# Start-up of the modulation product: splitting first-quarter weight tiles between the Vector and Tensor engines, and the order of the first projection units around it

A Trainium2 kernel in raw Bass, reviewed for correctness before it was run.

## The reference

~~~python
import jax, jax.numpy as jnp
from jax import lax
import numpy as np
import math
D_MODEL = 2048
BATCH = 1
SEQ = 256
DEPTH = 1
GMLP_WIDTH = 1024
GMLP_GROUPS = 8
GMLP_GROUP_DIM = GMLP_WIDTH // GMLP_GROUPS
CHUNK = 128
ATTN_HEADS = 8
HEAD_DIM = 128
ATTN_WIDTH = ATTN_HEADS * HEAD_DIM
Q_LORA_RANK = 512
IDX_HEADS = 16
IDX_HEAD_DIM = 64
IDX_ROPE_DIM = 32
INDEX_TOPK = 256
QUERY_BLOCK = 128
ROPE_THETA = 10000.0
FFN_HIDDEN = -(-8 * D_MODEL // (3 * 256)) * 256
N_MOD = 6
NORM_EPS = 1e-6
COL_UV = 0
COL_QLAT = COL_UV + 2 * GMLP_WIDTH
COL_K = COL_QLAT + Q_LORA_RANK
COL_V = COL_K + ATTN_WIDTH
COL_KIDX = COL_V + ATTN_WIDTH
COL_IDXW = COL_KIDX + IDX_HEAD_DIM
COL_GATE = COL_IDXW + IDX_HEADS
IN_COLS = COL_GATE + 2 * D_MODEL
def rms_norm(x, g):
    xf = x.astype(jnp.float32)
    y = xf * lax.rsqrt(jnp.mean(xf * xf, axis=-1, keepdims=True) + NORM_EPS)
    return (y * g.astype(jnp.float32)).astype(x.dtype)
def layer_norm(x, g, b):
    xf = x.astype(jnp.float32)
    mu = jnp.mean(xf, axis=-1, keepdims=True)
    xc = xf - mu
    var = jnp.mean(xc * xc, axis=-1, keepdims=True)
    return (xc * lax.rsqrt(var + NORM_EPS) * g.astype(jnp.float32) + b.astype(jnp.float32)).astype(x.dtype)
def rope_tables(seq, dim):
    inv = 1.0 / (ROPE_THETA ** (jnp.arange(0, dim, 2, dtype=jnp.float32) / dim))
    ang = jnp.arange(seq, dtype=jnp.float32)[:, None] * inv[None, :]
    return jnp.cos(ang), jnp.sin(ang)
def apply_rope(x, cos, sin):
    xf = x.astype(jnp.float32)
    half = xf.shape[-1] // 2
    x1, x2 = xf[..., :half], xf[..., half:]
    c = cos[None, :, None, :]
    s = sin[None, :, None, :]
    return jnp.concatenate([x1 * c - x2 * s, x2 * c + x1 * s], axis=-1).astype(x.dtype)
def apply_partial_rope(x, cos, sin):
    return jnp.concatenate([apply_rope(x[..., :IDX_ROPE_DIM], cos, sin), x[..., IDX_ROPE_DIM:]], axis=-1)
def gmlp_spatial_gating(uv, ln_g, ln_b, w_s, b_s):
    B, S, _ = uv.shape
    z = jax.nn.gelu(uv)
    u, v = z[..., :GMLP_WIDTH], z[..., GMLP_WIDTH:]
    v = layer_norm(v, ln_g, ln_b)
    v = v.reshape(B, S // CHUNK, CHUNK, GMLP_GROUPS, GMLP_GROUP_DIM)
    causal = jnp.tril(jnp.ones((CHUNK, CHUNK), dtype=bool))
    w = jnp.where(causal[None], w_s, 0).astype(v.dtype)
    sv = jnp.einsum('gts,bcsgd->bctgd', w, v) + b_s.T.astype(v.dtype)[None, None, :, :, None]
    return u * sv.reshape(B, S, GMLP_WIDTH)
def dsa_attention(q, k, v, q_idx, k_idx, idx_w):
    B, S, H, Dh = q.shape
    topk = min(INDEX_TOPK, S // 4)
    n_blocks = S // QUERY_BLOCK
    key_pos = jnp.arange(S)
    scale = HEAD_DIM ** -0.5
    gather = jax.vmap(lambda kk, ii: kk[ii])
    def one_block(i):
        t0 = i * QUERY_BLOCK
        qb = lax.dynamic_slice_in_dim(q, t0, QUERY_BLOCK, axis=1)
        qib = lax.dynamic_slice_in_dim(q_idx, t0, QUERY_BLOCK, axis=1)
        wb = lax.dynamic_slice_in_dim(idx_w, t0, QUERY_BLOCK, axis=1)
        q_pos = t0 + jnp.arange(QUERY_BLOCK)
        causal = key_pos[None, :] <= q_pos[:, None]
        logits = jnp.einsum('bqhd,bsd->bqhs', qib, k_idx).astype(jnp.float32)
        score = jnp.einsum('bqhs,bqh->bqs', jax.nn.relu(logits), wb.astype(jnp.float32))
        score = jnp.where(causal[None], score, -jnp.inf)
        _, sel = lax.top_k(score, topk)
        valid = sel <= q_pos[None, :, None]
        k_sel = gather(k, sel)
        v_sel = gather(v, sel)
        att = jnp.einsum('bqhd,bqkhd->bhqk', qb, k_sel).astype(jnp.float32) * scale
        att = jnp.where(valid[:, None], att, -jnp.inf)
        p = jax.nn.softmax(att, axis=-1).astype(v.dtype)
        return jnp.einsum('bhqk,bqkhd->bqhd', p, v_sel)
    out = lax.map(one_block, jnp.arange(n_blocks))
    return out.transpose(1, 0, 2, 3, 4).reshape(B, S, H * Dh)
def first_inputs(seed: int = 0) -> dict:
    key = jax.random.key(seed)
    ks = iter(jax.random.split(key, 32))
    f32 = jnp.float32
    def nrm(shape, scale):
        return jax.random.normal(next(ks), shape, f32) * scale
    def gain(shape):
        return 1.0 + 0.1 * jax.random.normal(next(ks), shape, f32)
    L = DEPTH
    return {
        "x": nrm((BATCH, SEQ, D_MODEL), 1.0),
        "c": nrm((BATCH, D_MODEL), 1.0),
        "w_mod": nrm((L, D_MODEL, N_MOD * D_MODEL), 0.5 * D_MODEL ** -0.5),
        "b_mod": nrm((L, N_MOD * D_MODEL), 0.01),
        "g_pre_mix": gain((L, D_MODEL)),
        "g_post_mix": gain((L, D_MODEL)),
        "w_in": nrm((L, D_MODEL, IN_COLS), D_MODEL ** -0.5),
        "gmlp_ln_g": gain((L, GMLP_WIDTH)),
        "gmlp_ln_b": nrm((L, GMLP_WIDTH), 0.02),
        "gmlp_w_s": nrm((L, GMLP_GROUPS, CHUNK, CHUNK), CHUNK ** -0.5),
        "gmlp_b_s": gain((L, GMLP_GROUPS, CHUNK)),
        "q_lat_norm_g": gain((L, Q_LORA_RANK)),
        "w_q_up": nrm((L, Q_LORA_RANK, ATTN_WIDTH), Q_LORA_RANK ** -0.5),
        "w_qidx_up": nrm((L, Q_LORA_RANK, IDX_HEADS * IDX_HEAD_DIM), Q_LORA_RANK ** -0.5),
        "kidx_ln_g": gain((L, IDX_HEAD_DIM)),
        "kidx_ln_b": nrm((L, IDX_HEAD_DIM), 0.02),
        "w_proj_a": nrm((L, GMLP_WIDTH, D_MODEL), GMLP_WIDTH ** -0.5),
        "w_proj_b": nrm((L, ATTN_WIDTH, D_MODEL), ATTN_WIDTH ** -0.5),
        "w_out": nrm((L, D_MODEL, D_MODEL), D_MODEL ** -0.5),
        "g_pre_ffn": gain((L, D_MODEL)),
        "g_post_ffn": gain((L, D_MODEL)),
        "w_ffn_gate": nrm((L, D_MODEL, FFN_HIDDEN), D_MODEL ** -0.5),
        "w_ffn_up": nrm((L, D_MODEL, FFN_HIDDEN), D_MODEL ** -0.5),
        "w_ffn_down": nrm((L, FFN_HIDDEN, D_MODEL), FFN_HIDDEN ** -0.5),
    }
def first_block(x, c, w_mod, b_mod, g_pre_mix, g_post_mix, w_in, gmlp_ln_g, gmlp_ln_b, gmlp_w_s, gmlp_b_s,
              q_lat_norm_g, w_q_up, w_qidx_up, kidx_ln_g, kidx_ln_b, w_proj_a, w_proj_b, w_out,
              g_pre_ffn, g_post_ffn, w_ffn_gate, w_ffn_up, w_ffn_down):
    B, S, D = x.shape
    cos_a, sin_a = rope_tables(S, HEAD_DIM)
    cos_i, sin_i = rope_tables(S, IDX_ROPE_DIM)
    idx_w_scale = (IDX_HEADS ** -0.5) * (IDX_HEAD_DIM ** -0.5)
    for l in range(DEPTH):
        mod = (c @ w_mod[l] + b_mod[l]).reshape(B, N_MOD, D)
        shift_m, scale_m, gate_m = mod[:, 0, None], mod[:, 1, None], mod[:, 2, None]
        shift_f, scale_f, gate_f = mod[:, 3, None], mod[:, 4, None], mod[:, 5, None]
        h = rms_norm(x, g_pre_mix[l]) * (1 + scale_m) + shift_m
        proj = h @ w_in[l]
        y_a = gmlp_spatial_gating(proj[..., COL_UV:COL_QLAT], gmlp_ln_g[l], gmlp_ln_b[l],
                                  gmlp_w_s[l], gmlp_b_s[l])
        q_lat = rms_norm(proj[..., COL_QLAT:COL_K], q_lat_norm_g[l])
        q = apply_rope((q_lat @ w_q_up[l]).reshape(B, S, ATTN_HEADS, HEAD_DIM), cos_a, sin_a)
        k = apply_rope(proj[..., COL_K:COL_V].reshape(B, S, ATTN_HEADS, HEAD_DIM), cos_a, sin_a)
        v = proj[..., COL_V:COL_KIDX].reshape(B, S, ATTN_HEADS, HEAD_DIM)
        q_idx = apply_partial_rope((q_lat @ w_qidx_up[l]).reshape(B, S, IDX_HEADS, IDX_HEAD_DIM), cos_i, sin_i)
        k_idx = layer_norm(proj[..., COL_KIDX:COL_IDXW], kidx_ln_g[l], kidx_ln_b[l])
        k_idx = apply_partial_rope(k_idx[:, :, None, :], cos_i, sin_i)[:, :, 0, :]
        idx_w = proj[..., COL_IDXW:COL_GATE] * idx_w_scale
        y_b = dsa_attention(q, k, v, q_idx, k_idx, idx_w)
        gates = jax.nn.sigmoid(proj[..., COL_GATE:])
        merged = gates[..., :D] * (y_a @ w_proj_a[l]) + gates[..., D:] * (y_b @ w_proj_b[l])
        mix_out = merged @ w_out[l]
        x = x + gate_m * rms_norm(mix_out, g_post_mix[l])
        h2 = rms_norm(x, g_pre_ffn[l]) * (1 + scale_f) + shift_f
        f = (jax.nn.silu(h2 @ w_ffn_gate[l]) * (h2 @ w_ffn_up[l])) @ w_ffn_down[l]
        x = x + gate_f * rms_norm(f, g_post_ffn[l])
    return x
DEPTH_2 = 2
N_A_LAYERS = DEPTH_2 // 2
N_B_LAYERS = DEPTH_2 - N_A_LAYERS
RMS_EPS = 1e-6
E_A = D_MODEL
POOL_WINDOWS = (2, 4, 8, 16)
N_POOL_GROUPS = len(POOL_WINDOWS)
POOL_GROUP_DIM = E_A // N_POOL_GROUPS
HEADS_PER_GROUP = D_MODEL // HEAD_DIM
DILATED_PAIRS = ((128, 1), (512, 4), (2048, 16))
N_DIL_GROUPS = len(DILATED_PAIRS)
E_B = HEADS_PER_GROUP * HEAD_DIM
NEG_INF = -1e30
def rmsnorm(x, g):
    xf = x.astype(jnp.float32)
    inv = lax.rsqrt(jnp.mean(xf * xf, axis=-1, keepdims=True) + RMS_EPS)
    return (xf * inv).astype(x.dtype) * g
def rope_tables_2(seq):
    inv_freq = 1.0 / (ROPE_THETA ** (jnp.arange(0, HEAD_DIM, 2, dtype=jnp.float32) / HEAD_DIM))
    ang = jnp.arange(seq, dtype=jnp.float32)[:, None] * inv_freq[None, :]
    return jnp.cos(ang), jnp.sin(ang)
def apply_rope_2(t, cos, sin):
    tf = t.astype(jnp.float32)
    t1, t2 = tf[..., : HEAD_DIM // 2], tf[..., HEAD_DIM // 2:]
    c, s = cos[None, :, None, :], sin[None, :, None, :]
    return jnp.concatenate([t1 * c - t2 * s, t2 * c + t1 * s], axis=-1).astype(t.dtype)
def multiscale_causal_pool(u):
    b, s, _ = u.shape
    u4 = u.reshape(b, s, N_POOL_GROUPS, POOL_GROUP_DIM)
    csum = jnp.cumsum(u4.astype(jnp.float32), axis=1)
    csum = jnp.concatenate([jnp.zeros_like(csum[:, :1]), csum], axis=1)
    win = jnp.asarray(POOL_WINDOWS, dtype=jnp.int32)
    t1 = jnp.arange(1, s + 1, dtype=jnp.int32)[:, None]
    lower = jnp.maximum(t1 - win[None, :], 0)
    c_lo = csum[:, lower, jnp.arange(N_POOL_GROUPS)[None, :], :]
    count = jnp.minimum(t1, win[None, :]).astype(jnp.float32)
    mean = (csum[:, 1:] - c_lo) / count[None, :, :, None]
    return (mean - u4.astype(jnp.float32)).astype(u.dtype)
def dilated_window_attention(q, k, v, window, dilation):
    b, s, h, hd = q.shape
    d = dilation
    nb = window // dilation
    m = s // d
    nblk = -(-m // nb)
    m_pad = nblk * nb
    def residues(t):
        return t.reshape(b, m, d, h, hd).transpose(0, 2, 3, 1, 4)
    qr, kr, vr = residues(q), residues(k), residues(v)
    qb = jnp.pad(qr, ((0, 0), (0, 0), (0, 0), (0, m_pad - m), (0, 0))).reshape(b, d, h, nblk, nb, hd)
    kv_pad = ((0, 0), (0, 0), (0, 0), (nb, m_pad - m), (0, 0))
    kp = jnp.pad(kr, kv_pad).reshape(b, d, h, nblk + 1, nb, hd)
    vp = jnp.pad(vr, kv_pad).reshape(b, d, h, nblk + 1, nb, hd)
    kb = jnp.concatenate([kp[:, :, :, :-1], kp[:, :, :, 1:]], axis=4)
    vb = jnp.concatenate([vp[:, :, :, :-1], vp[:, :, :, 1:]], axis=4)
    scores = jnp.einsum('bdhnqc,bdhnkc->bdhnqk', qb, kb).astype(jnp.float32) * (1.0 / math.sqrt(hd))
    r_idx = jnp.arange(nb)[:, None]
    c_idx = jnp.arange(2 * nb)[None, :]
    band = (c_idx >= r_idx) & (c_idx <= r_idx + nb)
    blk = jnp.arange(nblk)[:, None, None]
    mask = band[None] & (blk * nb + c_idx[None] >= nb)
    scores = jnp.where(mask[None, None, None], scores, NEG_INF)
    lse = jax.nn.logsumexp(scores, axis=-1)
    p = jnp.exp(scores - lse[..., None]).astype(v.dtype)
    out = jnp.einsum('bdhnqk,bdhnkc->bdhnqc', p, vb)
    out = out.reshape(b, d, h, m_pad, hd)[:, :, :, :m]
    lse = lse.reshape(b, d, h, m_pad)[:, :, :, :m]
    out = out.transpose(0, 3, 1, 2, 4).reshape(b, s, h, hd)
    lse = lse.transpose(0, 3, 1, 2).reshape(b, s, h)
    return out, lse
def second_inputs(seed: int = 0) -> dict:
    key = jax.random.key(seed)
    ks = jax.random.split(key, 13)
    f32 = jnp.float32
    x = jax.random.normal(ks[0], (BATCH, SEQ, D_MODEL), f32)
    norm_a = 1.0 + 0.1 * jax.random.normal(ks[1], (N_A_LAYERS, D_MODEL), f32)
    w_in_a = jax.random.normal(ks[2], (N_A_LAYERS, D_MODEL, 2 * E_A), f32) * D_MODEL ** -0.5
    w_grp_a = jax.random.normal(ks[3], (N_A_LAYERS, N_POOL_GROUPS, POOL_GROUP_DIM, POOL_GROUP_DIM), f32) * POOL_GROUP_DIM ** -0.5
    scale_a = 1.0 + 0.1 * jax.random.normal(ks[4], (N_A_LAYERS, E_A), f32)
    w_out_a = jax.random.normal(ks[5], (N_A_LAYERS, E_A, D_MODEL), f32) * E_A ** -0.5
    norm_kv = 1.0 + 0.1 * jax.random.normal(ks[6], (D_MODEL,), f32)
    w_k = jax.random.normal(ks[7], (D_MODEL, E_B), f32) * D_MODEL ** -0.5
    w_v = jax.random.normal(ks[8], (D_MODEL, E_B), f32) * D_MODEL ** -0.5
    norm_b = 1.0 + 0.1 * jax.random.normal(ks[9], (N_B_LAYERS, D_MODEL), f32)
    w_in_b = jax.random.normal(ks[10], (N_B_LAYERS, D_MODEL, N_DIL_GROUPS * E_B + E_B), f32) * D_MODEL ** -0.5
    w_out_b = jax.random.normal(ks[11], (N_B_LAYERS, E_B, D_MODEL), f32) * E_B ** -0.5
    norm_f = 1.0 + 0.1 * jax.random.normal(ks[12], (D_MODEL,), f32)
    return {"x": x, "norm_a": norm_a, "w_in_a": w_in_a, "w_grp_a": w_grp_a, "scale_a": scale_a,
            "w_out_a": w_out_a, "norm_kv": norm_kv, "w_k": w_k, "w_v": w_v, "norm_b": norm_b,
            "w_in_b": w_in_b, "w_out_b": w_out_b, "norm_f": norm_f}
def second_block(x, norm_a, w_in_a, w_grp_a, scale_a, w_out_a, norm_kv, w_k, w_v, norm_b, w_in_b, w_out_b, norm_f):
    b, s, _ = x.shape
    cos, sin = rope_tables_2(s)
    k_shared = None
    v_shared = None
    for layer in range(DEPTH_2):
        if layer < N_A_LAYERS:
            i = layer
            hdn = rmsnorm(x, norm_a[i])
            proj = hdn @ w_in_a[i]
            u, gate = proj[..., :E_A], proj[..., E_A:]
            pooled = multiscale_causal_pool(u)
            y = jnp.einsum('bsgc,gcd->bsgd', pooled, w_grp_a[i]).reshape(b, s, E_A) * scale_a[i]
            x = x + (y * jax.nn.silu(gate)) @ w_out_a[i]
            if layer == N_A_LAYERS - 1:
                kv_in = rmsnorm(x, norm_kv)
                k_shared = apply_rope_2((kv_in @ w_k).reshape(b, s, HEADS_PER_GROUP, HEAD_DIM), cos, sin)
                v_shared = (kv_in @ w_v).reshape(b, s, HEADS_PER_GROUP, HEAD_DIM)
        else:
            i = layer - N_A_LAYERS
            hdn = rmsnorm(x, norm_b[i])
            proj = hdn @ w_in_b[i]
            q_all = proj[..., : N_DIL_GROUPS * E_B].reshape(b, s, N_DIL_GROUPS, HEADS_PER_GROUP, HEAD_DIM)
            gate = proj[..., N_DIL_GROUPS * E_B:]
            outs = []
            lses = []
            for g, (window, dilation) in enumerate(DILATED_PAIRS):
                q = apply_rope_2(q_all[:, :, g], cos, sin)
                o_g, lse_g = dilated_window_attention(q, k_shared, v_shared, window, dilation)
                outs.append(o_g)
                lses.append(lse_g)
            alpha = jax.nn.softmax(jnp.stack(lses, axis=0), axis=0)
            merged = jnp.sum(alpha[..., None].astype(x.dtype) * jnp.stack(outs, axis=0), axis=0)
            merged = merged.reshape(b, s, E_B)
            x = x + (merged * jax.nn.silu(gate)) @ w_out_b[i]
    return rmsnorm(x, norm_f)
def setup_inputs(seed=0):
    out = dict(first_inputs(seed))
    for name, value in second_inputs(seed + 1).items():
        if name != "x":
            out[name + "_2"] = value
    return out
def reference(
    x, c, w_mod, b_mod, g_pre_mix, g_post_mix, w_in, gmlp_ln_g, gmlp_ln_b, gmlp_w_s, gmlp_b_s,
    q_lat_norm_g, w_q_up, w_qidx_up, kidx_ln_g, kidx_ln_b, w_proj_a, w_proj_b, w_out, g_pre_ffn,
    g_post_ffn, w_ffn_gate, w_ffn_up, w_ffn_down, norm_a_2, w_in_a_2, w_grp_a_2, scale_a_2,
    w_out_a_2, norm_kv_2, w_k_2, w_v_2, norm_b_2, w_in_b_2, w_out_b_2, norm_f_2,
):
    x = first_block(
        x, c, w_mod, b_mod, g_pre_mix, g_post_mix, w_in, gmlp_ln_g, gmlp_ln_b, gmlp_w_s,
        gmlp_b_s, q_lat_norm_g, w_q_up, w_qidx_up, kidx_ln_g, kidx_ln_b, w_proj_a, w_proj_b,
        w_out, g_pre_ffn, g_post_ffn, w_ffn_gate, w_ffn_up, w_ffn_down,
    )
    return second_block(
        x, norm_a_2, w_in_a_2, w_grp_a_2, scale_a_2, w_out_a_2, norm_kv_2, w_k_2, w_v_2,
        norm_b_2, w_in_b_2, w_out_b_2, norm_f_2,
    )
_drawn_inputs = setup_inputs
def setup_inputs(seed=0):
    import zlib
    import numpy as np
    out = dict(_drawn_inputs(seed))
    spreads = {}
    factors = {'gmlp_ln_b': 8.0, 'kidx_ln_b': 5.438, 'norm_kv_2': 3.58, 'norm_b_2': 3.432}
    for name, (base, spread) in spreads.items():
        noise = np.random.default_rng([zlib.crc32(name.encode()), seed]).standard_normal(out[name].shape)
        drawn = base * np.exp(spread * noise) if base else spread * noise
        out[name] = __import__('jax').numpy.asarray(drawn.astype(out[name].dtype))
    for name, factor in factors.items():
        out[name] = (out[name] * factor).astype(out[name].dtype)
    return out
~~~

## The kernel before

This version passed the check below.

Parts that the change does not touch are left out, as marked.

~~~python
from contextlib import ExitStack, contextmanager
import numpy as np
import concourse.bass as bass
from concourse import mybir
F32 = mybir.dt.float32
F32R = mybir.dt.float32r
BF16 = mybir.dt.bfloat16
ALU = mybir.AluOpType
ACT = mybir.ActivationFunctionType
AX_X = mybir.AxisListType.X
P = 128
TT = 2
T = TT * P
D = 2048
KD = D // P
N = 512
UNIT = 1024
RING = 4
GW = 1024
HEADS1, HEADS2, HD = 8, 16, 128
QLAT = 512
IH, IDIM, IROPE = 16, 64, 32
TOPK = 64
FFN = 5632
FT = FFN // N
FK = FFN // P
NG = 3
WINDOWS = (2, 4, 8, 16)
HN = NG * HD
EPS = 1e-6
SCALE = HD ** -0.5
IDX_SCALE = IH ** -0.5 * IDIM ** -0.5
BIG = 1e30
TAKEN = -3e38
START_BLOCKS = 8
LATE_BLOCKS = 16
FM, FM_COLS = {}, 0
for _name, _cols in (("c", KD), ("b_mod", 96), ("g_pre_mix", KD), ("g_post_mix", KD), ("qlat_g", 4),
                     ("g_pre_ffn", KD), ("g_post_ffn", KD), ("norm_a", KD), ("scale_a", KD),
                     ("norm_kv", KD), ("norm_b", KD), ("b_s", 8)):
    FM[_name] = FM_COLS
    FM_COLS += _cols
GATE_M, SCALE_F, SHIFT_F, GATE_F = (4 * (START_BLOCKS + 4 * i) for i in range(4))
A_UNITS = 4 * 19 + 8 + 8 * 8 + 4 * 8 + 4 * 8 + FT * 16 + 4 * (FK // 2) + 4 * 20 + 3 * 32
Q_HEADS = 4
Q_TILES = HEADS2 // Q_HEADS * NG
B_UNITS = Q_TILES * 8
C_UNITS = 64
QUARTERS = 4
START_UNITS = QUARTERS * KD
SUMS = QUARTERS + 1
START_PE = (5, 8)
FIRST_UNITS = 3
HALF_TILES = KD // 2
def start_used(m):
    return m - sum(tile < m for tile in START_PE)
START_USED = start_used(START_UNITS)
BASE_COLS = 64
PHASE = 19
PARTS = 8
PHASE3 = (QUARTERS - 1) * PHASE
(LATENT3, KIDX3, K3, V3, K3B, V3B, QI3, UV3, QI3B, UV3B, Q3, UU3, Q3B, UU3B, GATES0) = (
    PHASE3 + i for i in (0, 2, 3, 5, 7, 9, 11, 13, 15, 17, 19, 21, 23, 25, 27))
MERGE0, OUT0, FFN0 = GATES0 + 64, GATES0 + 96, GATES0 + 128
LOGITS0 = UV3B
SPATIAL0 = GATES0 + 15
HEAD_AT = [GATES0 + 23 + 4 * head for head in range(HEADS1)]
TURN0 = GATES0 + 57
assert HEAD_AT[-1] + 5 < TURN0
FFN_MOD = 9
def spaced(first, units, n):
    return [first + i * units // n for i in range(n)]
LATE = spaced(GATES0 + 20, 44, 44) + spaced(MERGE0, 32, 30) + spaced(OUT0, 24, 22) + spaced(FFN0 + 8, 128, 32)
LATE_WIDE = LATE_BLOCKS // 2
assert len(LATE) == len(set(LATE)) == LATE_WIDE * KD and LATE == sorted(LATE)
START_LEAD, START_LAST = 4, 16
START_AT = {}
for _q in range(QUARTERS - 1):
    for _kt in range(KD):
        _unit = START_LEAD + (_kt * (START_LAST + 1 - START_LEAD) + START_LAST - START_LEAD) // KD if _q == 0 else _kt
        START_AT.setdefault(_q * PHASE + _unit, []).append((_q + 1, _kt))
START_SLOTS, LATE_SLOTS = 6, 4
RING_LATE = (LATE_WIDE - 2) * KD
assert LATE[RING_LATE - 1] < FFN0 <= LATE[RING_LATE]
MODS = {unit: 1 for unit in LATE[RING_LATE:]}
LATE_SUMS = [LATE[b * KD + KD - 1] + (6 if 2 <= b < 5 else 4 if b == 5 else 3) * half for b in range(LATE_WIDE) for half in range(2)]
TAKES = [unit + (3 if i // 2 == 5 else 5) for i, unit in enumerate(LATE_SUMS)]
RING_MODS = START_UNITS + RING_LATE
STREAM = RING_MODS + 2 * KD + A_UNITS
NARROW = [q * PHASE + PHASE - 1 for q in range(QUARTERS - 1)] + [KIDX3]
TILES_BEFORE_GATES = (QUARTERS - 1) * PARTS + 12
TILES_BEFORE_MERGE = TILES_BEFORE_GATES + 8
TILES_BEFORE_OUT = TILES_BEFORE_MERGE + 8
TILES_BEFORE_DOWN = TILES_BEFORE_OUT + 4 + 2 * FT
TILES_BEFORE_OUT_A = TILES_BEFORE_DOWN + 4 + 8
TILES_BEFORE_OUT_B = TILES_BEFORE_OUT_A + 4 + 8 + Q_TILES + 4
TURNED_BEFORE_FFN = 2 + KD // 2 + 2
MERGED_TAKEN_AT = [MERGE0 + 8 * j + 19 for j in range(3)]
KX_COPIED = KD // 2 + 1
TOK_TURNED = KX_COPIED + 2, KX_COPIED + 4, KX_COPIED + 7, KX_COPIED + 9
COPIES_BEFORE_K2 = TOK_TURNED[3] + 4 + HEADS1
QB = A_UNITS
SCORES_AT = {h: QB + 24 * (h // Q_HEADS + 1) + 9 + 6 * (h % Q_HEADS) for h in range(HEADS2)}
TURNED_HEADS = 12
OUT_AT = {h: at + (4 if h >= TURNED_HEADS else 8 if h == TURNED_HEADS - 1 else 10) for h, at in SCORES_AT.items()}
GATE_B = QB + B_UNITS
MOVED = 16 * 16
GATE_TAKEN_AT = [GATE_B + 8 * t + 18 for t in range(3)]
# ... lines 109 to 136 left out
def two_blocks(nc, x_in, fm_in, row_in, table_in, mask1_in, mask2_in, pool_in, ws_in, kidx_in,
               wa, wb, wc, out):
    with ExitStack() as ctx:
        def sem(name):
            return ctx.enter_context(nc.semaphore(name))
# ... lines 142 to 158 left out
        fm = sb("fm", [P, FM_COLS])
        modfm = sb("modfm", [P, 96])
        fA = sb("fA", [P, KD])
        fG = sb("fG", [P, KD])
# ... lines 163 to 184 left out
        KB = 1024
# ... lines 186 to 229 left out
        gate_rows = nc.dram_tensor("gate_rows", (2, KD, P), F32, kind="Internal").ap()
# ... lines 231 to 270 left out
        acc = ctx.enter_context(nc.psum_tensor("acc", [P, 4, N], F32))
        tb = ctx.enter_context(nc.psum_tensor("tb", [P, 4, N], F32))
# ... lines 273 to 283 left out
        mod_used = sem("mod_used")
        mod_summed = sem("mod_summed")
        mod_based = sem("mod_based")
        start_normed = sem("start_normed")
        start_scaled = sem("start_scaled")
# ... lines 289 to 389 left out
        stored = sem("stored")
        def cols(start, n):
            return bass.ds(start, n) if not isinstance(start, int) else slice(start, start + n)
        def vec(name, k, n=1):
# ... lines 394 to 418 left out
        def _(sp):
# ... lines 420 to 430 left out
            def load_start(m):
                if m >= START_SLOTS:
                    free_of = m - START_SLOTS
                    if free_of in START_PE:
                        sp.wait_ge(mod_summed, START_PE.index(free_of) + 1)
                    else:
                        sp.wait_ge(mod_used, start_used(free_of + 1))
# ... lines 438 to 580 left out
        def _(act):
# ... lines 582 to 622 left out
            def square_tile(pair, col):
                tile_done(3)
                for tt in range(TT):
                    act.activation(junk[:, tt, :], acc[:, 2 * pair + tt, :], ACT.Square,
                                   accum_out=ssqp[:, tt, cols(col, 1)]).then_inc(evac, 1)
            def half_root(tt, base):
                act.wait_ge(half_squared, c.at("squared"))
                act.wait_ge(base_ready, base)
                act.activation(std[:, tt:tt + 1], ssqp[:, tt, 3:4], ACT.Sqrt, scale=1.0 / D, bias=var[:, tt:tt + 1])\
                    .then_inc(half_std, 1)
# ... lines 633 to 834 left out
            def sum_root(tt):
                act.wait_ge(poly_ready, tt + 1)
                act.activation(std[:, tt:tt + 1], poly[:, tt:tt + 1], ACT.Sqrt, bias=x_mean[:, tt:tt + 1]).then_inc(half_std, 1)
            act.wait_ge(half_done, c.up("half"))
            square_out(0)
            square_mix(3, 0)
# ... lines 841 to 908 left out
            for tt in range(TT):
                if tt == 0:
                    act.wait_ge(half_done, c.up("half"))
                else:
                    tile_done(1)
# ... lines 914 to 1119 left out
            n = c.up("acc1")
            base = c.up("base")
            for tt in range(TT):
                act.wait_ge(acc_free[2 + tt], n + 1)
                act.activation(junk[:, tt, :], x[:, tt, 3 * N:], ACT.Square, accum_out=ssqp[:, tt, 3:4]).then_inc(half_squared, 1)
                c.up("squared")
                half_root(tt, base)
                act.wait_ge(half_rstd, c.up("rstd"))
                for q in range(2):
# ... lines 1129 to 1133 left out
        def _(dve):
# ... lines 1135 to 1138 left out
            def split(units, n_wide=UNIT):
                for _ in range(units):
# ... lines 1141 to 1145 left out
                    if c.n.get("unit", 0) in LATE:
                        late_unit(LATE.index(c.n["unit"]))
                    r, s = c.slot("raw", RING), c.slot("unit", RING)
                    dve.wait_ge(hi_ready, c.up("unit"))
# ... lines 1150 to 1185 left out
            def add_up_block():
                dve.wait_ge(mod_read, c.at("took") + (SUMS + 2 + 1))
                dve.tensor_reduce(modfm[:, cols(c.at("took") * 4 + START_BLOCKS * 4, 4)],
                                  tb[:, 3, :].rearrange("p (q s) -> p q s", q=4), AX_X, ALU.add).then_inc(mod_taken, 1)
                c.up("took")
            def add_bias(start, n):
                dve.wait_ge(mod_taken, c.at("took") + SUMS)
                chain(dve.tensor_tensor(modfm[:, start:start + n], modfm[:, start:start + n], vec("b_mod", start, n), ALU.add))
            def gated_gain(gate, gain):
                dve.tensor_tensor(fG[:], modfm[:, gate:gate + KD], vec(gain, 0, KD), ALU.mult).then_inc(gate_ready, 1)
            def inverse_root():
                dve.wait_ge(std_ready, c.up("std"))
# ... lines 1198 to 1213 left out
            def layer_norm_stats(src, chunks):
# ... lines 1215 to 1223 left out
                inverse_root()
            def rotate(pair, dst, heads, dim, half, cos, sin, width=N, src=None, done=tok_ready):
                h4 = lambda ap: ap.rearrange("p (h d) -> p h d", h=heads)
                spread = lambda ap: ap.unsqueeze(1).to_broadcast([P, heads, ap.shape[-1]])
                rot = 2 * half
                for tt in range(TT):
                    at, tmp, o = h4(src(tt) if src else acc[:, 2 * pair + tt, 0:width]), h4(sgt[:, tt, 0:width]), h4(dst(tt))
                    ins = dve.tensor_tensor(tmp[:, :, 0:half], at[:, :, half:rot], spread(sin[:, tt, 0:half]), ALU.mult)
                    if tt == 1:
                        chain(ins)
                    dve.tensor_tensor(tmp[:, :, half:rot], at[:, :, 0:half], spread(sin[:, tt, half:rot]), ALU.mult)
                    ins = dve.tensor_tensor(o[:, :, 0:rot], at[:, :, 0:rot], spread(cos[:, tt, 0:rot]), ALU.mult)
                    if rot < dim:
# ... lines 1237 to 1251 left out
            def take_lo(dst, src_hi, k, b, gain=None, last=True):
                if gain is None:
                    ins = dve.tensor_tensor(dst[:, cols(k, 2), :], tb[:, b, :].rearrange("p (k t) -> p k t", k=2),
                                            src_hi[:, cols(k, 2), :].bitcast(F32), ALU.subtract)
                else:
                    for j in range(2):
                        ins = dve.scalar_tensor_tensor(dst[:, cols(k + j, 1), :], tb[:, b:b + 1, j * T:(j + 1) * T], gain(j),
                                                       src_hi[:, cols(k + j, 1), :].bitcast(F32), ALU.mult, ALU.subtract)
                if last:
                    ins.then_inc(tb_free[b], 1)
            def take_lo_tile(dst, src_hi, k, gain=None, banks=(0, 1)):
                for i, b in enumerate(banks):
                    dve.wait_ge(tr_hi, c.up("hi"))
                    take_lo(dst, src_hi, k + 2 * i, b, gain and (lambda j, i=i: gain(2 * i + j)))
            def masked_scores(att, parts, tokens):
                for dst, scores, mask, free in parts:
# ... lines 1268 to 1291 left out
            def start_rows(m):
                half, s = m // HALF_TILES, m % START_SLOTS
                dst = macc[:, 0, half * N:(half + 1) * N]
                first = m == (0, HALF_TILES + 1)[half]
                if not first:
                    dve.wait_ge(mod_used, start_used(m))
                dve.wait_ge(start_loaded[s], 16 * (m // START_SLOTS + 1))
                kt = m % HALF_TILES * 2
                if first:
                    ins = dve.tensor_scalar(dst, start_raw[s][:, 0:N], vec("c", kt), None, ALU.mult)
                else:
                    ins = dve.scalar_tensor_tensor(dst, start_raw[s][:, 0:N], vec("c", kt), dst, ALU.mult, ALU.add)
                chain(ins)
                dve.scalar_tensor_tensor(dst, start_raw[s][:, N:], vec("c", kt + 1), dst, ALU.mult, ALU.add).then_inc(mod_used, 1)
            h_now = sgt[:].rearrange("p t (k n) -> p (t k) n", k=2)
            def start_input(q):
                dve.wait_ge(mod_read, 2 + q + 2)
                m, k = q * 8, q * 4
                dve.tensor_tensor(modfm[:, m:m + 8], tb[:, 3, m:m + 8], vec("b_mod", m, 8), ALU.add).then_inc(mod_taken, 1)
                dve.wait_ge(mod_taken, q + 2)
                dve.scalar_tensor_tensor(fA[:, k:k + 4], modfm[:, m:m + 4], 1.0, vec("g_pre_mix", k, 4),
                                         ALU.add, ALU.mult).then_inc(fa_ready, 1)
            def pair_of(i):
                return lambda ap: ap.rearrange("p (s k) -> p s k", s=2)[:, :, 2 * i:2 * i + 2]
            def start_base(i):
                pair = pair_of(i)
                dve.wait_ge(mod_summed, i + 1)
                dve.tensor_tensor(pair(modfm[:, 0:8]), pair(tb[:, 3, BASE_COLS:BASE_COLS + 8]), pair(vec("b_mod", 0, 8)), ALU.add)                    .then_inc(mod_based, 1)
            def start_pair_input(i):
                k = 2 * i
                pair = pair_of(i)
                dve.wait_ge(mod_based, i + 1)
                dve.wait_ge(mod_read, 2 + i + 1)
                ins = dve.tensor_tensor(pair(modfm[:, 0:8]), pair(tb[:, 3, 0:8]), pair(modfm[:, 0:8]), ALU.add)
                ins.then_inc(mod_taken, 1)
                dve.wait_ge(mod_taken, i + 1)
                dve.scalar_tensor_tensor(fA[:, k:k + 2], modfm[:, k:k + 2], 1.0, vec("g_pre_mix", k, 2),
                                         ALU.add, ALU.mult).then_inc(fa_ready, 1)
                dve.wait_ge(fa_ready, i + 1)
            def start_pair(i):
                k = 2 * i
                for j in range(k, k + 2):
                    ins = dve.tensor_scalar(h_now[:, j, :], xnT[:, j, :], fA[:, j:j + 1], modfm[:, 4 + j:5 + j], ALU.mult, ALU.add)
                chain(ins)
                dve.wait_ge(in_hi, i + 1)
                dve.tensor_tensor(Hl[:, k:k + 2, :], h_now[:, k:k + 2, :], Hh[:, k:k + 2, :].bitcast(F32), ALU.subtract)\
                    .then_inc(in_split, 1)
            def start_lo(q):
                dve.wait_ge(in_hi, q + 2)
                dve.tensor_tensor(Hl[:, 4 * q:4 * q + 4, :], xnT[:, 4 * q:4 * q + 4, :], Hh[:, 4 * q:4 * q + 4, :].bitcast(F32), ALU.subtract)\
                    .then_inc(in_split, 1)
            dve.wait_ge(fm_loaded, 16)
            for m in range(HALF_TILES):
                if m not in START_PE:
                    start_rows(m)
                if m == 0:
                    dve.wait_ge(ssq_ready, c.up("ssq"))
                    rms(D)
                if m == HALF_TILES - 2:
                    start_base(0)
            for b in range(3):
                dve.wait_ge(tb_free[b], 1 + len(range(b, KD // 2, 3)))
            start_pair_input(0)
            c.up("unit", FIRST_UNITS)
            c.up("raw", FIRST_UNITS)
            for m in range(HALF_TILES, KD):
                if m not in START_PE:
                    start_rows(m)
                if m == HALF_TILES + 2:
                    start_base(1)
            dve.wait_ge(in_hi, 1)
            dve.tensor_tensor(Hl[:, 0:2, :], xnT[:, 0:2, :], Hh[:, 0:2, :].bitcast(F32), ALU.subtract).then_inc(in_split, 1)
            split_to(RING)
            start_pair_input(1)
            start_pair(1)
            def add_part(q, part, pair, last):
                dve.wait_ge(unit_used, RING + last + 1)
                for tt in range(TT):
                    dve.wait_ge(acc_free[2 * (part % 2) + tt], part // 2 + 2)
                    dve.tensor_tensor(part_at(part, tt), acc[:, 2 * pair + tt, :], part_at(part, tt), ALU.add)                        .then_inc(acc_free[2 * pair + tt], 1)
            split_to(PHASE - 1)
            start_input(1)
            split_to(PHASE + 1)
            start_lo(1)
            for q in range(1, QUARTERS - 1):
                for part in range(PARTS):
                    split_to(min(q * PHASE + 2 * part + 7, (q + 1) * PHASE - 1))
                    if part == PARTS - 2:
                        start_input(q + 1)
                        split_to((q + 1) * PHASE)
                        start_lo(q + 1)
                    if part == PARTS - 1:
                        split_to((q + 1) * PHASE + 2)
                    add_part(q, part, part % 2, q * PHASE + 2 * part + 3)
            dve.wait_ge(const_in, 5 * 16)
            split_to(V3)
# ... lines 1388 to 1498 left out
            def attended(head):
                dve.wait_ge(o_ready, c.up("o"))
                for tt in range(TT):
                    ins = dve.tensor_scalar(O1[:, tt, cols(head * HD, HD)], tb[:, 2, tt * P:(tt + 1) * P],
                                            resum[:, tt:tt + 1], None, ALU.mult)
                ins.then_inc(tb_free[2], 1)
# ... lines 1505 to 1522 left out
            def merge_a(j):
# ... lines 1524 to 1527 left out
                for tt in range(TT):
                    dve.tensor_tensor(tok[:, j % 2, tt, :], acc[:, tt, :], sg[:, tt, cols(j * N, N)], ALU.mult)\
                        .then_inc(acc_free[tt], 1)
            def merge_b(j):
# ... lines 1532 to 1535 left out
                for tt in range(TT):
                    dve.tensor_tensor(sgt[:, tt, :], acc[:, 2 + tt, :], sg[:, tt, cols(j * N + D, N)], ALU.mult)\
                        .then_inc(acc_free[2 + tt], 1)
                for tt in range(TT):
# ... lines 1540 to 1558 left out
            def gated_tile(dst, gains, pair, col, done=None):
                dve.wait_ge(gate_loaded, 16 if gains is gm1 else 32)
                for tt in range(TT):
                    dve.wait_ge(evac, c.up("evac"))
                    ins = dve.tensor_tensor(dst[:, tt, cols(col, N)], acc[:, 2 * pair + tt, :], gains[:, cols(col, N)], ALU.mult)
                    ins.then_inc(acc_free[2 * pair + tt], 1)
                    if done is not None:
# ... lines 1566 to 1589 left out
            add_bias(SCALE_F, 2 * KD)
            dve.scalar_tensor_tensor(fA[:], modfm[:, SCALE_F:SCALE_F + KD], 1.0, vec("g_pre_ffn", 0, KD), ALU.add, ALU.mult)
            base_of(slice(0, TT))
            def add_x(tt, i):
# ... lines 1594 to 1603 left out
            def summed(tt):
# ... lines 1605 to 1609 left out
                dve.tensor_scalar(poly[:, tt:tt + 1], poly[:, tt:tt + 1], rstd[:, tt:tt + 1], floor[:, tt:tt + 1], ALU.mult, ALU.max)\
                    .then_inc(poly_ready, 1)
            c.up("half")
            gained(0)
            add_x(0, 0)
# ... lines 1615 to 1630 left out
            def scaled(kt, b, at, k):
                return dve.tensor_scalar(sgt[:, k % 2, kt % 2 * T:(kt % 2 + 1) * T], tb[:, b, at:at + T], fA[:, kt:kt + 1],
                                         modfm[:, SHIFT_F + kt:SHIFT_F + kt + 1], ALU.mult, ALU.add)
            def split_x(k):
                return dve.tensor_tensor(Hl[:, 2 * k:2 * k + 2, :], sgt[:, k % 2, :].rearrange("p (k t) -> p k t", k=2),
# ... lines 1636 to 1846 left out
            def turn_queries(n):
# ... lines 1848 to 1854 left out
                turn_blocks(head_major, query_blocks)
            def softmax(head, between=None):
                split_to(SCORES_AT[head] + 5)
                dve.wait_ge(s_ready, c.up("s"))
# ... lines 1859 to 1861 left out
                masked_scores(att2, (
# ... lines 1863 to 1866 left out
                    ((1, slice(0, S1)), (0, slice(S1, S1 + NG * P))))
                if between is not None:
                    between()
                dve.wait_ge(exp_ready, c.up("exp"))
                dve.reciprocal((resum, resum2)[head % 2][:], esum[:])
                for g in range(1, NG):
                    for at, w in ((0, T), (S1, P)):
                        ins = dve.tensor_tensor(att2[:, at:at + w], att2[:, at:at + w], att2[:, at + g * w:at + (g + 1) * w],
                                                ALU.add)
                        if g == 1 and at:
                            chain(ins)
                if head >= TURNED_HEADS:
# ... lines 1879 to 1886 left out
            def attended(head):
                split_to(OUT_AT[head] + 4)
                dve.wait_ge(o_ready, c.up("o"))
                for tt in range(TT):
                    ins = dve.tensor_scalar(O2[:, tt, cols(head * HD, HD)], tb[:, 2, tt * P:(tt + 1) * P],
                                            (resum, resum2)[head % 2][:, tt:tt + 1], None, ALU.mult)
                if head < HEADS2 - 1:
# ... lines 1894 to 1922 left out
            for b in range(1, HEADS2 // Q_HEADS + 1):
# ... lines 1924 to 1941 left out
                else:
                    attended(head)
                    gated_lo(0)
                    softmax(head + 1, between=lambda: gated(1))
                    attended(head + 1)
                softmax(head + 2)
# ... lines 1948 to 1970 left out
            for tt in range(TT):
                if tt == 0:
                    dve.wait_ge(half_done, c.up("half"))
                else:
                    tile_done(0)
# ... lines 1976 to 1982 left out
        def _(pe):
# ... lines 1984 to 1988 left out
            for b in range(4):
                pe.sem_inc(acc_free[b], 1)
                pe.sem_inc(tb_free[b], 1)
            def products(dst, h, l, k, s, kts, n, first, last, remainder, between=None):
                for i in range(kts):
                    if i == 1 and between:
                        between()
                    for tt in range(TT):
                        a, b = h[:, k + i, tt * P:(tt + 1) * P], l[:, k + i, tt * P:(tt + 1) * P]
                        w = slice(i * n, (i + 1) * n)
                        pe.matmul(dst(tt), a, hi[:, s, w], start=first and i == 0, stop=False)
                        pe.matmul(dst(tt), b, hi[:, s, w], start=False, stop=False)
                pe.wait_ge(unit_split, remainder)
                for i in range(kts):
                    for tt in range(TT):
                        w = slice(i * n, (i + 1) * n)
                        mm = pe.matmul(dst(tt), h[:, k + i, tt * P:(tt + 1) * P], lo[:, s, w], start=False,
                                       stop=last and i == kts - 1)
                mm.then_inc(unit_used, 1)
            def open_tile(pair, n=N):
# ... lines 2009 to 2011 left out
                return lambda tt: acc[:, 2 * pair + tt, 0:n]
            def unit(dst, h, l, k, kts, n, first, last, between=None):
                s, u = c.slot("unit", RING), c.n.get("unit", 0)
                c.up("raw", 1 + MODS.get(u, 0))
                c.up("unit")
                pe.wait_ge(hi_ready, c.at("unit"))
                products(dst, h, l, k, s, kts, n, first, last, c.at("raw"), between)
                if u in LATE_SUMS:
                    late_sum(LATE_SUMS.index(u))
            def tile(h, l, pair, units, n=N, kts=2, k=0, dst=None, before={}, after={}, between=None):
                if dst is None:
                    dst = open_tile(pair, n)
                for i in range(units):
                    if i in before:
                        before[i]()
                    unit(dst, h, l, k + kts * i, kts, n, i == 0, i == units - 1, between if i == 0 else None)
                    if i in after:
                        after[i]()
            def tile_by_halves(h, l, pair, units):
# ... lines 2031 to 2037 left out
                for tt in range(TT):
                    for i, s, split in held:
                        if tt == 0:
                            pe.wait_ge(unit_split, split)
                        for j in range(2):
# ... lines 2043 to 2045 left out
                            pe.matmul(dst(tt), a, lo[:, s, w], start=False, stop=False)
                            mm = pe.matmul(dst(tt), b, hi[:, s, w], start=False, stop=i == units - 1 and j == 1)
                        if tt == TT - 1:
                            mm.then_inc(unit_used, 1)
# ... lines 2050 to 2079 left out
                    pe.wait_ge(relu_ready, IH)
                if block // 2 < LATE_WIDE - 2:
                    pe.wait_ge(mod_used, START_USED + (block // 2 + 1) * KD)
                if block >= LATE_BLOCKS - 4:
                    taken(3)
                pe.wait_ge(mod_taken, c.at("late") + SUMS)
                for q in range(4):
                    at = (block % 2 * 4 + q) * P
                    ins = pe.transpose(tb[:, 3, q * P:(q + 1) * P], late_sums(block // 2)[:, at:at + P], ident[:])
                ins.then_inc(mod_read, 1)
                c.up("late")
            def gate_rows_out(i):
                pe.wait_ge(gate_ready, i + 1)
                fill(2)
                pe.transpose(tb[0:KD, 2, 0:P], fG[:], ident[:]).then_inc(row_ready, 1)
            pe.wait_ge(ident_loaded, 16)
            pe.wait_ge(memory_set, 1)
            def start_sum(q):
                pe.wait_ge(mod_used, start_used((q + 1) * KD))
                for j in range(8):
                    ins = pe.matmul(tb[:, 3, cols(q * 8 + j, 1)], macc[:, q % 2, j * P:(j + 1) * P], ones[:],
                                    start=True, stop=True)
                ins.then_inc(mod_read, 1)
            half_columns = lambda half: [2 * half, 2 * half + 1, 4 + 2 * half, 5 + 2 * half]
            def sum_rows(m):
                half, s = m // HALF_TILES, m % START_SLOTS
                pe.wait_ge(start_loaded[s], 16 * (m // START_SLOTS + 1))
                for i, j in enumerate(half_columns(half)):
                    for r in range(2):
                        ins = pe.matmul(tb[:, 3, cols(BASE_COLS + j, 1)],
                                        start_raw[s][:, r * N + i * P:r * N + (i + 1) * P],
                                        vec("c", m % HALF_TILES * 2 + r), start=r == 0, stop=r == 1)
                ins.then_inc(mod_summed, 1)
            def sum_half(half):
                pe.wait_ge(mod_used, start_used((half + 1) * HALF_TILES))
                for i, j in enumerate(half_columns(half)):
                    ins = pe.matmul(tb[:, 3, j:j + 1], macc[:, 0, half * N + i * P:half * N + (i + 1) * P], ones[:],
                                    start=True, stop=True)
                ins.then_inc(mod_read, 1)
            def turn_ident(n):
                for _ in range(n):
                    pe.transpose(acc[:, 3, 0:P], ident[:], ident[:])
            turn_ident(76)
            pe.wait_ge(fm_loaded, 16)
            for k in range(KD // 2):
                if k % 4 == 0:
                    pe.wait_ge(start_normed, TT * (k // 4 + 1))
                if k == 6:
                    sum_rows(5)
                transpose_pair(lambda tt, j: xn[:, tt, (2 * k + j) * P:(2 * k + j + 1) * P], k % 3, tr_copy)
            def latent_unit(q, i):
                unit(lambda tt: tb[:, tt, :], Hh, Hl, 4 * q + 2 * i, 2, N, q == i == 0, q == QUARTERS - 1 and i == 1)
            def latent(q):
                for i in range(2):
                    latent_unit(q, i)
            def index_unit(q):
                s, u = c.slot("unit", RING), c.n.get("unit", 0)
                c.up("raw", 1 + MODS.get(u, 0))
                c.up("unit")
                pe.wait_ge(unit_split, c.at("raw"))
                for i in range(4):
                    w, k = slice(i * 80, (i + 1) * 80), 4 * q + i
                    last = q == QUARTERS - 1 and i == 3
                    pe.matmul(tb[0:80, 2, 0:T], hi[:, s, w], Hh[:, k, :], start=q == i == 0, stop=False)
                    pe.matmul(tb[0:80, 2, 0:T], lo[:, s, w], Hh[:, k, :], start=False, stop=False)
                    mm = pe.matmul(tb[0:80, 2, 0:T], hi[:, s, w], Hl[:, k, :], start=False, stop=last)
                mm.then_inc(unit_used, 1)
            def part_tile(q, pair, before={}, after={}):
                dst = open_tile(pair)
                for i in range(2):
                    if i in before:
                        before[i]()
                    unit(dst, Hh, Hl, 4 * q + 2 * i, 2, N, i == 0, i == 1)
                    if i in after:
                        after[i]()
            turn_ident(7)
            for b in range(3):
                fill(b)
            pe.wait_ge(mod_based, 1)
            sum_half(0)
            turn_ident(3)
            pe.wait_ge(mod_taken, 1)
            sum_rows(8)
            def unsplit_unit(dst):
                s = c.slot("unit", RING)
                c.up("raw")
                c.up("unit")
                pe.wait_ge(raw_loaded[s], 16)
                for k in range(2):
                    pe.wait_ge(start_scaled, k + 1)
                    for tt in range(TT):
                        mm = pe.matmul(dst(tt), xnT[:, k, tt * P:(tt + 1) * P], raw[:, s, k * N:(k + 1) * N], start=k == 0, stop=False)
                mm.then_inc(unit_used, 1)
            first_parts = [open_tile(0), open_tile(1)]
            for dst in (lambda tt: tb[:, tt, :], *first_parts):
                unsplit_unit(dst)
            pe.wait_ge(mod_based, 2)
            sum_half(1)
            for _ in range(20):
                pe.transpose(tb[:, 2, 0:P], ident[:], ident[:])
            pe.wait_ge(in_split, 2)
            latent_unit(0, 1)
            for dst in first_parts:
                unit(dst, Hh, Hl, 2, 2, N, False, True)
            for part in range(2, PARTS):
                part_tile(0, part % 2, before={0: lambda: start_sum(1)} if part == PARTS - 1 else {})
            index_unit(0)
            for q in range(1, QUARTERS - 1):
                pe.wait_ge(in_split, q + 2)
                latent(q)
                for part in range(PARTS):
                    part_tile(q, part % 2, before={1: lambda: start_sum(q + 1)} if part == 6 else {})
                index_unit(q)
            def index_weights():
                fill(2)
                for tt in range(TT):
                    ins = pe.transpose(tb[:, 2, tt * 80:(tt + 1) * 80], kxT[0:80, tt * P:(tt + 1) * P], ident[0:80, 0:80])
                ins.then_inc(tr_copy, 1)
            def latent_turned():
                taken(0, 1)
                transpose_tok(0, tr_split)
            def index_keys():
                pe.wait_ge(kidx_ready, 1)
                fill(2)
                for tt in range(TT):
                    ins = pe.transpose(tb[:, 2, tt * P:(tt + 1) * P], kd[:, tt, :], ident[:])
# ... lines 2206 to 2262 left out
            def output(head):
                taken(1)
                fill(2)
                vh = lambda tt: v[:, tt, cols(head * HD, HD)]
                pe.matmul(tb[:, 2, 0:HD], pt1[:, T:T + P], vh(0), start=True, stop=True)
                pe.matmul(tb[:, 2, HD:2 * HD], pt1[:, 0:P], vh(0), start=True, stop=False)
                pe.matmul(tb[:, 2, HD:2 * HD], pt1[:, P:T], vh(1), start=False, stop=True).then_inc(o_ready, 1)
            def after_gate(u):
# ... lines 2271 to 2276 left out
                head, step = divmod(u - HEAD_AT[0], 4)
                if step == 1 and 1 <= head <= HEADS1:
                    output(head - 1)
                if step == 0 and 0 <= head < HEADS1:
                    scores(head)
                if step == 3 and 0 <= head < HEADS1:
                    key_major(head)
                if 0 <= u - TURN0 < 6:
# ... lines 2285 to 2370 left out
            turn_x3(2)
            def pooling_group(g, before={}, after={}, between=None):
                def pooled():
                    read_out(0)
                    for b in range(2):
                        transpose_pair(lambda tt, j: u[:, tt, (2 * b + j) * P:(2 * b + j + 1) * P], 2 + b, u_turned)
                def group_banks():
                    pe.wait_ge(pool_split, g + 1)
                    fill(2)
                    fill(3)
                tile(Hh, Hl, 0, 8, before=before, after=after, between=between)
                tile(Hh, Hl, 1, 8, after={0: pooled})
                tile(ph, pl, None, 4, kts=1, dst=lambda tt: tb[:, 2 + tt, :], before={0: group_banks})
# ... lines 2384 to 2386 left out
            pooling_group(0, before={k: (lambda k=k: pe.wait_ge(*split_by[k])) for k in range(KD // 2)},
                          after={k: (lambda k=k: turn_x3(k + 3)) for k in range(KD // 2 - 3)},
                          between=lambda: pe.wait_ge(*second_x3))
            with c.loop(pe, 3, unit=20, raw=20, acc0=1, acc1=1, tb2=2, tb3=2) as g:
                pooling_group(g + 1)
# ... lines 2392 to 2440 left out
            def attention_after(unit):
                for head in range(HEADS2):
                    if head >= TURNED_HEADS and unit == SCORES_AT[head] + 3:
                        key_major(head)
                    if unit == OUT_AT[head]:
# ... lines 2446 to 2539 left out
_INS = ["x", "fm", "row", "table", "mask1", "mask2", "pool", "ws", "kidx", "wa", "wb", "wc"]
def kernel(**inputs):
# ... lines 2542 to 2545 left out
    for name, v in zip(_INS, _layout({k: np.asarray(v) for k, v in inputs.items()})):
        arrays[f"in_{name}_dram"] = v
        args.append(nc.dram_tensor(f"in_{name}_dram", v.shape, mybir.dt.from_np(v.dtype), kind="ExternalInput").ap())
    out = nc.dram_tensor("out_0_dram", (1, T, D), F32, kind="ExternalOutput").ap()
# ... lines 2550 to 2553 left out
~~~

## The change

The first quarter of `c @ w_mod` is on the critical path before any projection can finish, and the Vector engine accumulates most of its tiles. The change hands a third tile, 12, to the Tensor engine. Its column sums go into four further columns of `tb` bank 3, and `start_base(1)` folds them into `modfm` together with tile 8's sums and the bias. On the Tensor engine the new sums sit between the second and third unsplit units, and the second half's closing sums move inside the third unit, so fewer idle transposes are needed.

~~~diff
--- before.py
+++ after.py
@@ -48,9 +48,9 @@
 C_UNITS = 64
 QUARTERS = 4
 START_UNITS = QUARTERS * KD
 SUMS = QUARTERS + 1
-START_PE = (5, 8)
+START_PE = (5, 8, 12)
 FIRST_UNITS = 3
 HALF_TILES = KD // 2
 def start_used(m):
     return m - sum(tile < m for tile in START_PE)
@@ -1315,9 +1315,14 @@
                 return lambda ap: ap.rearrange("p (s k) -> p s k", s=2)[:, :, 2 * i:2 * i + 2]
             def start_base(i):
                 pair = pair_of(i)
                 dve.wait_ge(mod_summed, i + 1)
-                dve.tensor_tensor(pair(modfm[:, 0:8]), pair(tb[:, 3, BASE_COLS:BASE_COLS + 8]), pair(vec("b_mod", 0, 8)), ALU.add)                    .then_inc(mod_based, 1)
+                ins = dve.tensor_tensor(pair(modfm[:, 0:8]), pair(tb[:, 3, BASE_COLS:BASE_COLS + 8]), pair(vec("b_mod", 0, 8)), ALU.add)
+                if i == 1:
+                    chain(ins)
+                    dve.wait_ge(mod_summed, 3)
+                    ins = dve.tensor_tensor(pair(modfm[:, 0:8]), pair(tb[:, 3, BASE_COLS + 8:BASE_COLS + 16]), pair(modfm[:, 0:8]), ALU.add)
+                ins.then_inc(mod_based, 1)
             def start_pair_input(i):
                 k = 2 * i
                 pair = pair_of(i)
                 dve.wait_ge(mod_based, i + 1)
@@ -1356,9 +1361,9 @@
             c.up("raw", FIRST_UNITS)
             for m in range(HALF_TILES, KD):
                 if m not in START_PE:
                     start_rows(m)
-                if m == HALF_TILES + 2:
+                if m == KD - 2:
                     start_base(1)
             dve.wait_ge(in_hi, 1)
             dve.tensor_tensor(Hl[:, 0:2, :], xnT[:, 0:2, :], Hh[:, 0:2, :].bitcast(F32), ALU.subtract).then_inc(in_split, 1)
             split_to(RING)
@@ -2103,11 +2108,12 @@
             half_columns = lambda half: [2 * half, 2 * half + 1, 4 + 2 * half, 5 + 2 * half]
             def sum_rows(m):
                 half, s = m // HALF_TILES, m % START_SLOTS
                 pe.wait_ge(start_loaded[s], 16 * (m // START_SLOTS + 1))
+                base = BASE_COLS + 8 * [tile for tile in START_PE if tile // HALF_TILES == half].index(m)
                 for i, j in enumerate(half_columns(half)):
                     for r in range(2):
-                        ins = pe.matmul(tb[:, 3, cols(BASE_COLS + j, 1)],
+                        ins = pe.matmul(tb[:, 3, cols(base + j, 1)],
                                         start_raw[s][:, r * N + i * P:r * N + (i + 1) * P],
                                         vec("c", m % HALF_TILES * 2 + r), start=r == 0, stop=r == 1)
                 ins.then_inc(mod_summed, 1)
             def sum_half(half):
@@ -2159,24 +2165,29 @@
             sum_half(0)
             turn_ident(3)
             pe.wait_ge(mod_taken, 1)
             sum_rows(8)
-            def unsplit_unit(dst):
+            def unsplit_unit(dst, between=None):
                 s = c.slot("unit", RING)
                 c.up("raw")
                 c.up("unit")
                 pe.wait_ge(raw_loaded[s], 16)
                 for k in range(2):
                     pe.wait_ge(start_scaled, k + 1)
                     for tt in range(TT):
                         mm = pe.matmul(dst(tt), xnT[:, k, tt * P:(tt + 1) * P], raw[:, s, k * N:(k + 1) * N], start=k == 0, stop=False)
+                    if k == 0 and between:
+                        between()
                 mm.then_inc(unit_used, 1)
             first_parts = [open_tile(0), open_tile(1)]
-            for dst in (lambda tt: tb[:, tt, :], *first_parts):
-                unsplit_unit(dst)
-            pe.wait_ge(mod_based, 2)
-            sum_half(1)
-            for _ in range(20):
+            def second_half():
+                pe.wait_ge(mod_based, 2)
+                sum_half(1)
+            unsplit_unit(lambda tt: tb[:, tt, :])
+            unsplit_unit(first_parts[0])
+            sum_rows(12)
+            unsplit_unit(first_parts[1], between=second_half)
+            for _ in range(8):
                 pe.transpose(tb[:, 2, 0:P], ident[:], ident[:])
             pe.wait_ge(in_split, 2)
             latent_unit(0, 1)
             for dst in first_parts:
~~~

## The check

The check is the build for the chip, then a run in the instruction-level simulator with its race detector on. The run must end, and the outputs must be finite and agree with the reference within bounds. The ways it can end:

A. it passes
B. a data race: two accesses to the same memory (SBUF, PSUM or DRAM) that nothing orders, a PSUM bank conflict among them
C. a semaphore race: a wait that different increments can meet, or an increment or clear that is not ordered with a wait and can change what the wait sees
D. deadlock or hang: instructions wait on each other for ever, whether the build finds the cycle, the simulator stops, or the run times out
E. NaN or inf turns up in an output or on the way
F. wrong values: finite, but they differ from the reference by more than the check allows
G. a read of memory that was never written or still holds another tile's data, or an access out of bounds
H. the build refuses the kernel: no space, an operand or instruction that the hardware rules do not allow, or a check of the builder such as low-precision accumulation
I. the chip stops the program with an error

## The review, before the run

**Tile counts.** `start_used` follows `START_PE`, so the waits shift consistently. `start_rows(13)` waits for `mod_used` 13 − 3 = 10. The Vector engine has by then finished tiles 0–4, 6, 7, 9, 10 and 11, which is ten. `sum_half(1)` waits for `start_used(16)` = 13, reached after tile 15. `START_USED` becomes 61, and the late waits use that name. Safe where shown.

**Slot reuse.** Tile 12 lies in slot 0 and `sum_rows(12)` waits for `start_loaded[0]` at 48. Its load waits for `start_used(7)` = 6, which covers tile 6. Tile 18 reuses the slot after `mod_summed` 3, since `START_PE.index(12) + 1` is 3. The Tensor engine issues 5, 8, 12 in that order and is the only visible incrementer. Safe.

**Columns and values.** `base` is 64 for tiles 5 and 8, and 72 for tile 12. `half_columns(1)` gives 2, 3, 6, 7, so tile 12 writes columns 74, 75, 78, 79. `pair_of(1)` over `BASE_COLS + 8:BASE_COLS + 16` reads exactly these. The multipliers are `c` columns 8 and 9, as `start_rows(12)` would use. Each column closes its two-matmul group before the next starts, so clearing written-bits loses no sum.

**Same-engine dependency.** The second add in `start_base(1)` reads `modfm` written by the first, and `chain(ins)` separates them. `mod_based` still rises once per call.

**Deadlock.** `start_base(1)` now needs `mod_summed` 3, hence two unsplit units, their raw loads and `start_scaled` 2. `start_scaled` 2 stems from `start_pair_input(0)`, which comes earlier on the Vector engine, and the raw loads follow tile loads that wait only for earlier `start_rows` calls. `second_half` waits for `mod_based` 2 only after `sum_rows(12)` was issued. No cycle is visible, unless the sync queue places tile 18 before raw units 0 and 1, which `START_AT` makes unlikely.

**Interleaved accumulation.** `sum_half(1)` inside the third unit writes `tb` bank 3 while the open group is in `acc` banks 2 and 3. No bits are shared.

**Bank 3 of `tb`: least trust.** The existing protocol alternates the engines over the whole bank, even for disjoint columns:
- `sum_rows(5)` → `mod_summed` 1 → `start_base(0)` reads.
- `pe.wait_ge(mod_based, 1)` → `sum_half(0)` writes.
- `start_pair_input(0)` reads → `pe.wait_ge(mod_taken, 1)` → `sum_rows(8)` writes.
- `start_base(1)` reads → `pe.wait_ge(mod_based, 2)` → `sum_half(1)` writes.

The new `sum_rows(12)` breaks the alternation. On the Tensor engine it follows `sum_rows(8)` and two unsplit units, waiting only for its tile's load. It does not wait for the Vector engine's read.

In the other direction, the first add of `start_base(1)` reads columns 66, 67, 70, 71 after `dve.wait_ge(mod_summed, i + 1)`, which is 2. That proves only that `sum_rows(8)` finished. The wait for 3 comes after this read. `start_rows(13)` and `start_rows(14)` add nothing, because tile 14's load depends on `mod_summed` 2, not 3.

So a Vector read and Tensor writes touch one bank on all 128 partitions with no order between them. The Trainium skill's PSUM page says such accesses collide by bank and quadrant even at different columns.

Moving the call to `KD - 2` makes the read later but supplies no ordering. Two unsplit fp32 units before `sum_rows(12)` can delay the writes by several microseconds, so actual overlap is plausible too. Waiting for 3 before the first add would close the gap.

What could save it is a detector that compares bytes only, or one that credits the wait with the semaphore's later value.

A 25%, B 65%, C 2%, D 3%, E 1%, F 2%, G 1%, H 1%, I 0%.

Forecast: B.

## The result

The version failed with a data race.

~~~text
PsumBankConflict: PSUM bank conflict (core 0): DVE READ(tb) and the earlier PE WRITE(tb) both use PSUM bank 7, partitions 0-31, and nothing orders them: the earlier instruction is PE instruction #154 and engine DVE is only synchronized with PE instructions through #138. Two engines may not access one 2048-byte PSUM bank within the same 32-partition quadrant at the same time, reads included and whether or not their bytes overlap (here partitions 0-127 on PE and 0-127 on DVE): the bank is one single-ported RAM per partition and the hardware does not arbitrate. On trn2 the NEFF runs to completion and NRT reports TRAINIUM_NC_ERROR_TYPE_PSUM_COLLISION (NRT_EXEC_COMPLETED_WITH_ERR, code 1004), a colliding read can return corrupted data and a colliding Activation or DVE write is mostly dropped; measured for every pairing of a PE write, an Activation read or write and a DVE read or write in one block, clean across quadrants and across banks. Order the two with a semaphore wait, or put them on different banks. (neuron-cc's scheduler fences such pairs, in a pass concourse does not run; Tile serializes the accesses to each PSUM bank.)
Prior Instruction I-9536 :  PE Matmult out=[dt.float32@tb_set+1615:[[2048, 128], [1, 1]]] in=[dt.float32@fm_57_set+9:[[252, 128], [1, 1]], dt.float32@start_raw0_118_set+896:[[1024, 128], [1, 128]]] start_tensor_calc=False stop_tensor_calc=True tile_size=(128, 128) tile_position=(0, 0)  update:S[mod_summed]++1
Current Instruction I-5308 : DVE TensorTensor wait:S[mod_summed]>=2 out=[dt.float32@modfm_58_set+2:[[96, 128], [4, 2], [1, 2]]] in=[dt.float32@tb_set+1602:[[2048, 128], [4, 2], [1, 2]], dt.float32@fm_57_set+18:[[252, 128], [4, 2], [1, 2]]] op=AluOpType.add  update:S[dve_chain]++1
~~~

## The repair

A later version passed the same check. Against the failing version:

~~~diff
--- before.py
+++ after.py
@@ -1309,23 +1309,22 @@
                 m, k = q * 8, q * 4
                 dve.tensor_tensor(modfm[:, m:m + 8], tb[:, 3, m:m + 8], vec("b_mod", m, 8), ALU.add).then_inc(mod_taken, 1)
                 dve.wait_ge(mod_taken, q + 2)
                 dve.scalar_tensor_tensor(fA[:, k:k + 4], modfm[:, m:m + 4], 1.0, vec("g_pre_mix", k, 4),
                                          ALU.add, ALU.mult).then_inc(fa_ready, 1)
             def pair_of(i):
                 return lambda ap: ap.rearrange("p (s k) -> p s k", s=2)[:, :, 2 * i:2 * i + 2]
             def start_base(i):
                 pair = pair_of(i)
-                dve.wait_ge(mod_summed, i + 1)
+                dve.wait_ge(mod_summed, (1, 3)[i])
                 ins = dve.tensor_tensor(pair(modfm[:, 0:8]), pair(tb[:, 3, BASE_COLS:BASE_COLS + 8]), pair(vec("b_mod", 0, 8)), ALU.add)
                 if i == 1:
                     chain(ins)
-                    dve.wait_ge(mod_summed, 3)
                     ins = dve.tensor_tensor(pair(modfm[:, 0:8]), pair(tb[:, 3, BASE_COLS + 8:BASE_COLS + 16]), pair(modfm[:, 0:8]), ALU.add)
                 ins.then_inc(mod_based, 1)
             def start_pair_input(i):
                 k = 2 * i
                 pair = pair_of(i)
                 dve.wait_ge(mod_based, i + 1)
                 dve.wait_ge(mod_read, 2 + i + 1)
                 ins = dve.tensor_tensor(pair(modfm[:, 0:8]), pair(tb[:, 3, 0:8]), pair(modfm[:, 0:8]), ALU.add)
                 ins.then_inc(mod_taken, 1)
~~~

## Which parts matter

Each of these was run through the same check:

- only the part of the repair at lines 1318 to 1318 (from `dve.wait_ge(mod_summed, i + 1)`) of the failing version: passed the check
- only the part of the repair at lines 1322 to 1322 (from `dve.wait_ge(mod_summed, 3)`) of the failing version: failed with a data race, as before

## Why

**The lines at fault.** `start_base(1)` begins with `dve.wait_ge(mod_summed, i + 1)`, which is a wait for 2. Its first add then reads `tb` bank 3 at once. Only afterwards comes `dve.wait_ge(mod_summed, 3)`. On the Tensor engine `sum_rows(12)` writes the same bank, with no wait for that add before it: its only visible wait is on `start_loaded[s]`.

**Reading the message.** In `tb`, bank 3 starts at element 3 × 512 = 1536.
- The prior instruction writes element 1615, which is column 79. With `base` = 64 + 8 = 72 and `j` = 7, this is the last column of `sum_rows(12)`. Its weight offset 896 is `r * N + i * P` with r = 1 and i = 3, and its multiplier is `fm` column 9, or 12 % 8 × 2 + 1. It makes the third `mod_summed` increment.
- The current instruction reads from element 1602, which is column 66 or `BASE_COLS + 2`. It takes `fm` column 18, or `b_mod` plus 2, waits for `mod_summed` ≥ 2 and updates `dve_chain`. That is the first add of `start_base(1)`.

The bytes are disjoint, but the bank and all four partition quadrants are shared.

**The gap from 138 to 154.** Value 2 proves that `sum_rows(8)` is done. After it the Tensor engine issues one unsplit unit of four matmuls, another of four, and the eight matmuls of `sum_rows(12)`. That makes 16, exactly the distance from #138 to #154. So #138 fits the last matmul of `sum_rows(8)`. The tool does not state its numbering, so this is a match rather than a statement by the tool.

**Why the old version was clean here.** There the next Tensor engine write to this bank after `sum_rows(8)` was `sum_half(1)`, which followed `pe.wait_ge(mod_based, 2)`. The Vector engine's read was therefore finished first. The change puts a second writer before that handshake. It protects the add that consumes the new columns but not the add in front of it. Moving the call to `KD - 2` adds no order: the last tile taken before it, 14, loads after `mod_summed` 2 (14 − 6 = 8, index 1, plus 1).

**The repair.** `dve.wait_ge(mod_summed, (1, 3)[i])` makes the first read for `i == 1` wait for the last `sum_rows(12)` matmul. Both adds then follow all writes to columns 66–79. The next write, `sum_half(1)`, still waits for `mod_based` 2, which the second add raises. For `i == 0` the value remains 1. The next write to the bank after `sum_rows(5)` is `sum_half(0)`, which waits for `mod_based` 1, and `sum_rows(8)` after it waits for `mod_taken` 1.

This orders the accesses in both directions, so it is a cure and not a way to silence the check. The run with only line 1318 passed. The run with only line 1322 removed failed as before. Removing the inner wait therefore has nothing to do with the cure; once the outer wait asks for 3, the inner one is redundant.

**Not settled.** The message proves missing order. It does not show that the two instructions overlapped in time.

## On a chip

Yes, potentially: the Trainium skill's PSUM page says a TensorE write and a VectorE read in one bank and quadrant at the same time raise `PSUM_COLLISION` (status 1004), even at disjoint columns, and that the colliding read mostly gets wrong data. Here that could put wrong values into the base sums in `modfm`. Whether the two would overlap on a given chip run is not shown.

## The review in hindsight

The forecast was right and for the right reason. The deciding step was to list the bank's accesses as a strict alternation and then see that "The new `sum_rows(12)` breaks the alternation." It next asked what value 2 proves: "That proves only that `sum_rows(8)` finished." The tool's two instructions are exactly this pair, and "Waiting for 3 before the first add would close the gap" is the repair that passed.

One remark has no support: that the unsplit units "can delay the writes by several microseconds". No timing of these units is shown, and the forecast did not need it, since the report rests on missing order. The second doubt, a detector that "credits the wait with the semaphore's later value", is answered by the message: the Vector engine was credited only through #138, although #154 came earlier in the run.

## What to carry to other kernels

When a new producer is added to a PSUM bank that two engines hand back and forth, list every access to the bank in each engine's order and check that something orders each pair of accesses from different engines that share a quadrant. A wait placed before the instruction that reads the new columns does not cover an earlier read of other columns in the same bank. Check what the wait in front of the first such read proves, because the rule goes by bank and quadrant and not by bytes. Before raising that wait, check that the new producer does not itself wait for that read.
